# A change to a kernel

A Trainium2 kernel in Tile for eight cores. Each change is traced through the code before it is run; then its result is given, and at the end why.

## The inputs

From the reference program:

~~~python
D_MODEL = 1024
BATCH = 1
SEQ = 2048
DEPTH = 1
CHUNK = 64
MEM_LEN = 256
FOX_HEADS = 8
FOX_HEAD_DIM = 64
FOX_WIDTH = FOX_HEADS * FOX_HEAD_DIM
POOL_WIDTH = D_MODEL - FOX_WIDTH
POOL_WINDOWS = (2, 4, 8, 16)
POOL_GROUPS = len(POOL_WINDOWS)
POOL_GROUP_DIM = POOL_WIDTH // POOL_GROUPS
IN_COLS = 3 * FOX_WIDTH + POOL_WIDTH + FOX_HEADS
MEM_HEADS = 4
MEM_HEAD_DIM = 128
MEM_WIDTH = MEM_HEADS * MEM_HEAD_DIM
D_FF = ((-(-8 * D_MODEL // 3) + 255) // 256) * 256
Q_BLOCK = 128
EPS = 1e-6
kernel_name = "fox_pool_hybrid_encoder"
_drawn_inputs = setup_float32
def setup_float32(seed: int = 0) -> dict:
    key = jax.random.key(0)
    ks = jax.random.split(key, 24)
    f32 = jnp.float32
    D = D_MODEL
    def nrm(k, shape, fan_in):
        return jax.random.normal(k, shape, f32) * (fan_in ** -0.5)
    def gain(k, shape):
        return 1.0 + 0.05 * jax.random.normal(k, shape, f32)
    return {
        "x": jax.random.normal(ks[0], (BATCH, SEQ, D), f32),
        "mem": jax.random.normal(ks[1], (BATCH, MEM_LEN, D), f32),
        "g_mix": gain(ks[2], (DEPTH, D)),
        "w_in": nrm(ks[3], (DEPTH, D, IN_COLS), D),
        "b_forget": 3.0 + 0.5 * jax.random.normal(ks[4], (DEPTH, FOX_HEADS), f32),
        "g_q_fox": gain(ks[5], (DEPTH, FOX_HEAD_DIM)),
        "g_k_fox": gain(ks[6], (DEPTH, FOX_HEAD_DIM)),
        "w_pool": nrm(ks[7], (DEPTH, POOL_GROUPS, POOL_GROUP_DIM, POOL_GROUP_DIM), POOL_GROUP_DIM),
        "pool_scale": gain(ks[8], (DEPTH, POOL_WIDTH)),
        "w_out": nrm(ks[9], (DEPTH, D, D), D),
        "g_mem_q": gain(ks[10], (DEPTH, D)),
        "g_mem_kv": gain(ks[11], (DEPTH, D)),
        "w_mem_q": nrm(ks[12], (DEPTH, D, MEM_WIDTH), D),
        "w_mem_kv": nrm(ks[13], (DEPTH, D, 2 * MEM_WIDTH), D),
        "g_q_mem": gain(ks[14], (DEPTH, MEM_HEAD_DIM)),
        "g_k_mem": gain(ks[15], (DEPTH, MEM_HEAD_DIM)),
        "w_mem_out": nrm(ks[16], (DEPTH, MEM_WIDTH, D), MEM_WIDTH),
        "g_ffn": gain(ks[17], (DEPTH, D)),
        "w_gate_up": nrm(ks[18], (DEPTH, D, 2 * D_FF), D),
        "w_down": nrm(ks[19], (DEPTH, D_FF, D), D_FF),
    }
def setup_float32(seed=0):
    import zlib
    import numpy as np
    out = dict(_drawn_inputs(seed))
    spreads = {}
    factors = {'g_q_fox': 6.075,
     'g_k_fox': 5.966,
     'g_mem_q': 8.0,
     'g_mem_kv': 8.0,
     'g_q_mem': 8.0,
     'g_k_mem': 8.0,
     'g_ffn': 8.0}
    for name, (base, spread) in spreads.items():
        noise = np.random.default_rng([zlib.crc32(name.encode()), seed]).standard_normal(out[name].shape)
        drawn = base * np.exp(spread * noise) if base else spread * noise
        out[name] = __import__('jax').numpy.asarray(drawn.astype(out[name].dtype))
    for name, factor in factors.items():
        out[name] = (out[name] * factor).astype(out[name].dtype)
    return out
def setup_inputs():
    return {k: jnp.asarray(v).astype(jnp.bfloat16) for k, v in setup_float32(0).items()}
~~~

## The kernel

This version passes the check below.

~~~python
import numpy as np
import ml_dtypes
import concourse.bass as bass
import concourse.tile as tile
from concourse import mybir
from concourse.kernels.custom_comms.mesh import (
    tile_mesh_allgather_device,
    tile_mesh_alltoall_device,
)
BF = mybir.dt.bfloat16
HF = mybir.dt.float16
F32 = mybir.dt.float32
ALU = mybir.AluOpType
ACT = mybir.ActivationFunctionType
AX = mybir.AxisListType
GROUPS = [list(range(8))]
EPS = 1e-6
NEG = -1.0e30
FT = 22
def input_shard_spec():
    allc = ("core_a", "core_b", "hbm")
    return {"w_mem_kv": (None, None, allc), "b_forget": (None, allc)}
def _tables():
    bf = ml_dtypes.bfloat16
    i = np.arange(128)
    ident = np.eye(128)
    mask_n = np.where(i[None, :] <= i[:, None], 0.0, NEG)
    mask_t = mask_n.T
    cb = np.concatenate([ident, mask_n, mask_t], axis=1).astype(bf)
    tri = (i[:, None] <= i[None, :]).astype(np.float32)
    cf = np.concatenate([tri, np.ones((128, 128))], axis=1).astype(np.float32)
    band = np.zeros((8, 128, 3, 128))
    for c in range(8):
        w = (2, 4, 8, 16)[c // 2]
        t = i[None, :]
        s = i[:, None]
        inside = (s <= t) & (s > t - w)
        band[c, :, 0] = inside / w - (s == t)
        band[c, :, 1] = (s - 128 > t - w) / w
        band[c, :, 2] = inside / np.minimum(t + 1, w) - (s == t)
    return cb, cf, band.astype(np.float16), ident.astype(np.float16)
def kernel(tc, ins, outs):
    nc = tc.nc
    out = outs[0][0]
    x = ins["x"][0]
    cb_np, cf_np, band_np, id_np = _tables()
    cb_d = nc.inline_tensor(cb_np, name="cb")
    id_d = nc.inline_tensor(id_np, name="idh")
    cf_d = nc.inline_tensor(cf_np, name="cf")
    band_d = nc.inline_tensor(band_np, name="band")
    land = [nc.dram_tensor(f"land{i}", [8 * 128, 1024], BF) for i in range(2)]
    pid = nc.partition_id()
    GU0, T0, R0, W0 = 0, 65536, 90112, 135168
    MQ0, MO0, AA0 = 151552, 159744, 167936
    with (
        tc.tile_pool(name="big", bufs=1) as big,
        tc.tile_pool(name="cst", bufs=1) as cst,
        tc.tile_pool(name="main", bufs=1) as mp,
        tc.tile_pool(name="sm", bufs=3) as sm,
        tc.tile_pool(name="ps", bufs=2, space=bass.MemoryType.PSUM) as ps,
    ):
        nc.scalar.preload_act_table_set("natural_log_exp_and_others")
        def bank(name, tag="m"):
            return ps.tile([128, 512], F32, tag=tag, name=name)
        def tbank(name, dt=HF, tag="m"):
            return ps.tile([128, 1024], dt, tag=tag, name=name)
        winb = big.tile([128, 8, 258], BF, offset=T0 + 18048, name="winb")
        win = big.tile([128, 8, 258], HF, offset=R0 + 10240, name="win")
        w_in = ins["w_in"][0].rearrange("(k p) c -> p k c", p=128)
        cb = cst.tile([128, 3, 128], BF, name="cbt")
        nc.sync.dma_start(out=cb[:], in_=cb_d[:, :].rearrange("p (a b) -> p a b", a=3))
        gr = cst.tile([38, 128], BF, name="gr")
        row = 0
        for nm, n in (("g_mix", 8), ("g_mem_q", 8), ("g_mem_kv", 8), ("g_ffn", 8), ("pool_scale", 4), ("g_q_mem", 1), ("g_k_mem", 1)):
            eng = nc.sync if row == 0 else nc.gpsimd
            eng.dma_start(out=gr[row : row + n, :], in_=ins[nm][0].rearrange("(k p) -> k p", p=128))
            row += n
        for j in range(4):
            nc.scalar.dma_start(
                out=winb[:, :, j * 64 : (j + 1) * 64],
                in_=w_in[:, :, bass.ds(pid * 64 + j * 512, 64)],
            )
        with nc.allow_non_contiguous_dma("forget column"):
            nc.scalar.dma_start(
                out=winb[:, :, 256:257], in_=w_in[:, :, bass.ds(pid + 2048, 1)]
            )
        xT = [big.tile([128, 8, 256], BF, offset=GU0 + 32768 + 4096 * n, name=f"xT{n}") for n in range(8)]
        for n in range(8):
            nc.sync.dma_start_transpose(out=xT[n][:], in_=x[n * 256 : (n + 1) * 256, :])
        gk2 = cst.tile([128, 2, 64], BF, name="gk2")
        nc.gpsimd.dma_start(out=gk2[:, 0, :], in_=ins["g_q_fox"][:, :].to_broadcast([128, 64]))
        nc.gpsimd.dma_start(out=gk2[:, 1, :], in_=ins["g_k_fox"][:, :].to_broadcast([128, 64]))
        identh = cst.tile([128, 128], HF, name="identh")
        nc.gpsimd.dma_start(out=identh[:], in_=id_d[:, :])
        cf = big.tile([128, 256], F32, offset=R0 + 31136, name="cft")
        nc.gpsimd.dma_start(out=cf[:], in_=cf_d[:, :])
        bfg = cst.tile([128, 1], BF, name="bfg")
        with nc.allow_non_contiguous_dma("broadcast scalar"):
            nc.gpsimd.dma_start(out=bfg[:], in_=ins["b_forget"][:, :].to_broadcast([128, 1]))
        band = cst.tile([128, 3, 128], HF, name="bandt")
        nc.gpsimd.dma_start(out=band[:], in_=band_d[bass.ds(pid, 1)].rearrange("o p a b -> p (o a) b"))
        gB = [big.tile([128, 1024], BF, offset=R0 + 32768 + 2048 * n, name=f"gB{n}") for n in range(2)]
        for n, nm in enumerate(("g_mem_q", "g_ffn")):
            nc.gpsimd.dma_start(out=gB[n][:], in_=ins[nm][:, :].to_broadcast([128, 1024]))
        ident, mask_n, mask_t = cb[:, 0, :], cb[:, 1, :], cb[:, 2, :]
        tri, ones = cf[:, 0:128], cf[:, 128:256]
        neg_half = cst.tile([128, 16], F32, name="neg_half")
        nc.vector.memset(neg_half[:], -0.5)
        ones_b = cst.tile([128, 2], BF, name="ones_b")
        nc.vector.memset(ones_b[:], 1.0)
        gt = cst.tile([128, 40], F32, name="gt")
        gp = tbank("gp", BF)
        nc.tensor.transpose(gp[:, 0:8], gr[0:8, :], ident[0:8, 0:8])
        nc.vector.tensor_copy(gt[:, 0:8], gp[:, 0:8])
        for k in range(8):
            nc.vector.tensor_scalar(win[:, k, 0:257], winb[:, k, 0:257], gt[:, k : k + 1], None, op0=ALU.mult)
        gp2 = tbank("gp2", BF)
        nc.tensor.transpose(gp2[:, 0:38], gr[:], ident[0:38, 0:38])
        nc.vector.tensor_copy(gt[:, 8:38], gp2[:, 8:38])
        gfox = cst.tile([128, 64], F32, name="gfox")
        nc.vector.scalar_tensor_tensor(gfox[:], gk2[:, 0, :], 0.125, gk2[:, 1, :], op0=ALU.mult, op1=ALU.mult)
        gmem = cst.tile([128, 1], F32, name="gmem")
        nc.vector.scalar_tensor_tensor(gmem[:], gt[:, 36:37], 128.0 ** -0.5, gt[:, 37:38], op0=ALU.mult, op1=ALU.mult)
        bfg32 = cst.tile([128, 1], F32, name="bfg32")
        nc.vector.tensor_copy(bfg32[:], bfg[:])
        kts, qts, v1s, pzs, qns, kns = [], [], [], [], [], []
        for ch in range(4):
            kts.append(big.tile([128, 512], HF, offset=R0 + 18464 + 1024 * ch, name=f"kt{ch}"))
            qts.append(big.tile([128, 512], HF, offset=AA0 + 1024 * ch, name=f"qt{ch}"))
            v1s.append(big.tile([128, 4, 66], HF, offset=R0 + 22560 + 544 * ch, name=f"v1{ch}"))
            pzs.append(big.tile([128, 4, 128], HF, offset=R0 + 24736 + 1024 * ch, name=f"pz{ch}"))
            qns.append(big.tile([128, 4, 72], HF, offset=R0 + 28832 + 576 * ch, name=f"qn{ch}"))
            nc.gpsimd.memset(v1s[ch][:, :, 64:66], 1.0)
            nc.gpsimd.memset(pzs[ch][:, :, 0:64], 0.0)
            nc.gpsimd.memset(qns[ch][:, :, 64:67], 64.0)
        for n in range(2):
            kns.append(big.tile([128, 4, 72], HF, offset=T0 + 15616 + 576 * n, name=f"kn{n}"))
            nc.gpsimd.memset(kns[n][:, :, 67:69], 64.0)
        cats = [big.tile([128, 128], HF, offset=T0 + 17536 + 256 * n, name=f"cat{n}") for n in range(2)]
        for n in range(2):
            nc.gpsimd.memset(cats[n][:, 64:128], 0.0)
        lsum = cst.tile([128, 16], F32, name="lsum")
        nc.vector.memset(lsum[:], 0.0)
        lsg = cst.tile([128, 16], F32, name="lsg")
        zcur = {}
        def p1_tile(i):
            ch, j = i // 4, i % 4
            if j == 0:
                zcur[ch] = big.tile([128, 4, 264], F32, tag="zs", offset=T0 + 4096, bufs=2, name="zs")
            zs = zcur[ch]
            xi = xT[i // 2][:, :, (i % 2) * 128 : (i % 2 + 1) * 128]
            sq = big.tile([128, 8, 128], BF, offset=T0, bufs=2, tag="sq", name="sq")
            nc.scalar.activation(sq[:], xi, ACT.Square)
            zp = bank("zp")
            for k in range(8):
                nc.tensor.matmul(zp[:, 0:257], lhsT=xi[:, k, :], rhs=win[:, k, 0:257], start=(k == 0), stop=(k == 7))
            for k in range(8):
                nc.tensor.matmul(zp[:, 257:258], lhsT=sq[:, k, :], rhs=ones_b[:, 0:1], start=(k == 0), stop=(k == 7))
            nc.any.tensor_copy(zs[:, j, 0:258], zp[:, 0:258])
        def p1_fin(ch):
            t0 = ch * 4
            zs, kn, qn = zcur[ch], kns[ch % 2], qns[ch]
            qk2 = big.tile([128, 4, 128], F32, tag="qk2", offset=T0 + 12544, name="qk2")
            nc.scalar.activation(qk2[:], zs[:, :, 0:128], ACT.Square)
            st = sm.tile([128, 3, 4], F32, tag="st", name="st")
            ss = sm.tile([128, 4, 2], F32, tag="ssz", name="ssz")
            nc.vector.reduce_sum(ss[:], qk2[:].rearrange("p j (a d) -> p j a d", a=2), axis=AX.X)
            nc.vector.tensor_scalar(st[:, 2, :], zs[:, :, 257], 1.0 / 1024, EPS, op0=ALU.mult, op1=ALU.add)
            em = sm.tile([128, 4], F32, tag="em", name="em")
            nc.vector.tensor_scalar(em[:], st[:, 2, :], EPS, None, op0=ALU.mult)
            for a in range(2):
                nc.vector.scalar_tensor_tensor(st[:, a, :], ss[:, :, a], 1.0 / 64, em[:], op0=ALU.mult, op1=ALU.add)
            rr = sm.tile([128, 3, 4], F32, tag="rr", name="rr")
            nc.gpsimd.tensor_tensor(rr[:].rearrange("p a b -> p (a b)"), st[:].rearrange("p a b -> p (a b)"), neg_half[:, 0:12], op=ALU.pow)
            kf = big.tile([128, 4, 64], F32, tag="kf", offset=T0 + 14592, name="kf")
            nc.gpsimd.tensor_tensor(kf[:], zs[:, :, 64:128], gfox[:].unsqueeze(1).to_broadcast([128, 4, 64]), op=ALU.mult)
            def rb(a):
                return rr[:, a, :].unsqueeze(2).to_broadcast([128, 4, 64])
            fz = sm.tile([128, 4], F32, tag="fz", name="fz")
            nc.vector.tensor_mul(fz[:], zs[:, :, 256], rr[:, 2, :])
            nc.vector.tensor_scalar(fz[:], fz[:], bfg32[:], None, op0=ALU.add)
            nc.vector.tensor_mul(qn[:, :, 0:64], zs[:, :, 0:64], rb(0))
            nc.vector.tensor_mul(kn[:, :, 0:64], kf[:], rb(1))
            fa = sm.tile([128, 4], F32, tag="fa", name="fa")
            nc.vector.scalar_tensor_tensor(fa[:], fz[:], -1.0, fz[:], op0=ALU.mult, op1=ALU.min)
            nc.scalar.activation(fa[:], fa[:], ACT.Exp)
            nc.scalar.activation(fa[:], fa[:], ACT.Ln, bias=1.0)
            nc.vector.scalar_tensor_tensor(lsg[:, t0 : t0 + 4], fz[:], 0.0, fa[:], op0=ALU.min, op1=ALU.subtract)
            for j in range(4):
                i = t0 + j
                if i:
                    nc.vector.tensor_add(lsum[:, i : i + 1], lsum[:, i - 1 : i], lsg[:, i - 1 : i])
            cp = bank("cp")
            nc.tensor.matmul(cp[:, 0:4], lhsT=tri, rhs=lsg[:, t0 : t0 + 4], start=True, stop=False)
            nc.tensor.matmul(cp[:, 0:4], lhsT=ones, rhs=lsum[:, t0 : t0 + 4], start=False, stop=True)
            ncs = sm.tile([128, 4], F32, tag="ncs", name="ncs")
            nc.vector.tensor_scalar(ncs[:], cp[:, 0:4], -1.0 / 64, None, op0=ALU.mult)
            for m in range(3):
                nc.vector.tensor_copy(kn[:, :, 64 + m], ncs[:])
                if m < 2:
                    nc.vector.tensor_sub(ncs[:], ncs[:], kn[:, :, 64 + m])
            kp = tbank("kp")
            for j in range(4):
                nc.tensor.transpose(kp[0:67, 512 + j * 128 : 640 + j * 128], qn[:, j, 0:67], identh[:])
            for j in range(4):
                nc.tensor.transpose(kp[0:69, j * 128 : (j + 1) * 128], kn[:, j, 0:69], identh[:])
            nc.vector.tensor_copy(qts[ch][0:67, :], kp[0:67, 512:1024])
            nc.vector.tensor_copy(kts[ch][0:69, :], kp[0:69, 0:512])
            nc.gpsimd.tensor_tensor(v1s[ch][:, :, 0:64], zs[:, :, 128:192], rb(2), op=ALU.mult)
            nc.gpsimd.tensor_tensor(pzs[ch][:, :, 64:128], zs[:, :, 192:256], rb(2), op=ALU.mult)
        sends, recvs = [], []
        for s in range(2):
            sends.append(big.tile([128, 8, 128], HF, offset=R0 + 14368 + 2048 * s, name=f"send{s}"))
            recvs.append(mp.tile([128, 8, 128], HF, name=f"recv{s}"))
        mxs, q2s, pcs, ops = {}, {}, {}, {}
        def nch(i):
            return i // 4 + 1
        def width(i, c):
            return min(i + 1 - c * 4, 4)
        def pass1(i, c):
            if c == 0:
                mxs[i] = sm.tile([128, 4], F32, tag="mx", name="mx")
            n = width(i, c)
            s1 = bank("s1", "a")
            last = c == nch(i) - 1
            nc.tensor.matmul(s1[:, 0 : n * 128], lhsT=qts[i // 4][0:67, i % 4 * 128 : i % 4 * 128 + 128], rhs=kts[c][0:67, 0 : n * 128], start=True, stop=not last)
            if last:
                nc.tensor.matmul(s1[:, (n - 1) * 128 : n * 128], lhsT=ident, rhs=mask_n, start=False, stop=True)
            nc.vector.reduce_max(mxs[i][:, c : c + 1], s1[:, 0 : n * 128], axis=AX.X)
        def rowmax(i):
            mx = mxs.pop(i)
            qn, j = qns[i // 4], i % 4
            nm = mx[:, 0:1]
            if nch(i) > 1:
                nm = sm.tile([128, 1], F32, tag="nm", name="nm")[:]
                nc.vector.tensor_reduce(nm, mx[:, 0 : nch(i)], axis=AX.X, op=ALU.max)
            nc.vector.tensor_scalar(qn[:, j, 67:68], nm, -1.0 / 64, None, op0=ALU.mult)
            nc.vector.scalar_tensor_tensor(qn[:, j, 68:69], nm, -1.0 / 64, qn[:, j, 67:68], op0=ALU.mult, op1=ALU.subtract)
        def q2(i):
            q2p = tbank("q2p")
            nc.tensor.transpose(q2p[0:69, 0:128], qns[i // 4][:, i % 4, 0:69], identh[:])
            q2s[i] = big.tile([128, 128], HF, tag="q2", offset=T0 + 16768, bufs=3, name="q2")
            nc.vector.tensor_copy(q2s[i][0:69, :], q2p[0:69, 0:128])
        def pass2(i, c):
            n = width(i, c)
            s2 = bank("s2", "b")
            for j in range(n):
                sl = s2[:, j * 128 : (j + 1) * 128]
                diag = c * 4 + j == i
                nc.tensor.matmul(sl, lhsT=kts[c][0:69, j * 128 : (j + 1) * 128], rhs=q2s[i][0:69, :], start=True, stop=not diag)
                if diag:
                    nc.tensor.matmul(sl, lhsT=ident, rhs=mask_t, start=False, stop=True)
            pc = big.tile([128, 512], HF, offset=AA0 + 4096, bufs=3, tag="pc", name="pc")
            nc.scalar.activation(pc[:, 0 : n * 128], s2[:, 0 : n * 128], ACT.Exp)
            pcs[i, c] = pc
        def pv(i, c):
            if c == 0:
                ops[i] = bank("op", "o")
            pc = pcs.pop((i, c))
            for j in range(width(i, c)):
                nc.tensor.matmul(ops[i][:, 0:65], lhsT=pc[:, j * 128 : (j + 1) * 128], rhs=v1s[c][:, j, 0:65], start=(c + j == 0), stop=(c * 4 + j == i))
        def fin(i):
            op, cat = ops.pop(i), cats[i % 2]
            rl = sm.tile([128, 1], F32, tag="rl", name="rl")
            nc.vector.reciprocal(rl[:], op[:, 64:65])
            nc.vector.tensor_scalar(cat[:, 0:64], op[:, 0:64], rl[:], None, op0=ALU.mult)
            cp2 = op[:, 128:256]
            nc.tensor.matmul(cp2, lhsT=pzs[i // 4][:, i % 4, :], rhs=band[:, 2 if i == 0 else 0, :], start=True, stop=False)
            if i:
                nc.tensor.matmul(cp2, lhsT=pzs[(i - 1) // 4][:, (i - 1) % 4, :], rhs=band[:, 1, :], start=False, stop=False)
            nc.tensor.matmul(cp2, lhsT=cat[:], rhs=identh[:], start=False, stop=True)
            nc.any.tensor_copy(sends[i // 8][:, i % 8, :], cp2)
        def attention(i):
            nxt = nch(i + 1) if i < 15 else 0
            for c in range(max(nch(i), nxt)):
                if c < nch(i):
                    pass2(i, c)
                if c < nxt:
                    pass1(i + 1, c)
                if 0 < c <= nch(i):
                    pv(i, c - 1)
            if i < 15:
                rowmax(i + 1)
            if (i, nch(i) - 1) in pcs:
                pv(i, nch(i) - 1)
            if i < 15:
                q2(i + 1)
            fin(i)
        gu = [big.tile([128, 8, 2, 512 if f < 20 else 256], BF, offset=GU0 + f * 4096, name=f"gu{f}") for f in range(0, FT, 4)]
        wc = big.tile([128, 8, 1024], HF, offset=W0, name="wc")
        wop = big.tile([128, 4, 1024], BF, offset=MO0, name="wop")
        wef = big.tile([128, 4, 1024], HF, offset=MQ0, name="wef")
        wpl = big.tile([128, 4, 128], BF, offset=T0 + 22176, name="wpl")
        def load_mid():
            w_out = ins["w_out"][0]
            nc.sync.dma_start(out=wop[:], in_=w_out[512:1024, :].rearrange("(g p) c -> p g c", p=128))
            nc.sync.dma_start(out=wpl[:], in_=ins["w_pool"][0].rearrange("g p d -> p g d"))
            nc.gpsimd.dma_start(out=wc[0:64, :, :], in_=w_out[0:512, :].rearrange("(r p) c -> p r c", p=64))
        def fold_pool():
            tp = tbank("tp", BF)
            for g in range(4):
                nc.tensor.transpose(tp[:, g * 128 : (g + 1) * 128], wpl[:, g, :], ident)
            wps = big.tile([128, 4, 128], HF, offset=T0 + 23200, name="wps")
            for g in range(4):
                nc.vector.tensor_scalar(wps[:, g, :], tp[:, g * 128 : (g + 1) * 128], gt[:, 32 + g : 33 + g], None, op0=ALU.mult)
            for g in range(4):
                for hf in range(2):
                    ep = bank("ep")
                    nc.tensor.matmul(ep[:], lhsT=wps[:, g, :], rhs=wop[:, g, hf * 512 : (hf + 1) * 512], start=True, stop=True)
                    nc.scalar.copy(wef[0:64, g, hf * 512 : (hf + 1) * 512], ep[0:64, :])
                    nc.scalar.copy(wc[64:128, 2 * g + 1, hf * 512 : (hf + 1) * 512], ep[64:128, :])
            nc.sync.dma_start(out=wc[64:128, 0:8:2, :], in_=wef[0:64, :, :])
        kvs = sm.tile([128, 2, 128], HF, tag="kvs", bufs=1, name="kvs")
        kva = big.tile([128, 8, 256], HF, offset=R0 + 38400, name="kva")
        mkt = big.tile([128, 4, 256], HF, offset=R0 + 43008, name="mkt")
        def mem_load():
            wkvb = big.tile([128, 8, 128], BF, offset=R0 + 4096, name="wkvb")
            wkv = big.tile([128, 8, 128], HF, offset=AA0 + 7168, name="wkv")
            nc.sync.dma_start(out=wkvb[:], in_=ins["w_mem_kv"][0].rearrange("(k p) c -> p k c", p=128))
            mts = []
            for m in range(2):
                mt = big.tile([128, 1024], BF, offset=R0 + 2048 * m, name=f"mt{m}")
                nc.sync.dma_start(out=mt[:], in_=ins["mem"][0, m * 128 : (m + 1) * 128, :])
                mts.append(mt)
            return (wkv, wkvb), mts
        def rstd(ss, n, scale, tag):
            t = sm.tile([128, 4], F32, tag=tag + "t", bufs=2, name=tag + "t")
            nc.vector.tensor_scalar(t[:, 0:n], ss, scale, EPS, op0=ALU.mult, op1=ALU.add)
            r = sm.tile([128, 4], F32, tag=tag + "r", bufs=2, name=tag + "r")
            nc.gpsimd.tensor_tensor(r[:, 0:n], t[:, 0:n], neg_half[:, 0:n], op=ALU.pow)
            return r
        def mem_kv(wkv, mts):
            wkv, wkvb = wkv
            for k in range(8):
                nc.gpsimd.tensor_scalar(wkv[:, k, :], wkvb[:, k, :], gt[:, 16 + k : 17 + k], None, op0=ALU.mult)
            mT = big.tile([128, 2, 1024], BF, offset=R0 + 6144, name="mT")
            for m in range(2):
                junk = big.tile([128, 8, 128], BF, tag="sq", bufs=2, offset=T0, name="junk")
                ss = sm.tile([128, 1], F32, tag="ssm", bufs=2, name="ssm")
                nc.scalar.activation(junk[:].rearrange("p a b -> p (a b)"), mts[m][:], ACT.Square, accum_out=ss[:])
                r = rstd(ss[:], 1, 1.0 / 1024, "rm")
                mp_ = tbank("mp_", BF)
                for k in range(8):
                    nc.tensor.transpose(mp_[:, k * 128 : (k + 1) * 128], mts[m][:, k * 128 : (k + 1) * 128], ident)
                nc.vector.tensor_copy(mT[:, m, :], mp_[:])
                zb = bank("zb")
                for k in range(8):
                    nc.tensor.matmul(zb[:, 0:128], lhsT=mT[:, m, k * 128 : (k + 1) * 128], rhs=wkv[:, k, :], start=(k == 0), stop=(k == 7))
                nc.vector.tensor_scalar(kvs[:, m, :], zb[:, 0:128], r[:, 0:1], None, op0=ALU.mult)
            tile_mesh_allgather_device(tc, kva[:], kvs[:].rearrange("p a b -> p (a b)"), "R P F -> S P R F", replica_groups=GROUPS, stream="kv")
        def mem_keys():
            for m in range(2):
                src = kva[:, 0:4, m * 128 : (m + 1) * 128]
                sq = mp.tile([128, 4, 128], F32, tag="p2", bufs=2, name="sqk")
                nc.vector.tensor_mul(sq[:], src, src)
                ss = sm.tile([128, 4], F32, tag="ssk", bufs=2, name="ssk")
                nc.vector.reduce_sum(ss[:], sq[:], axis=AX.X)
                r = rstd(ss[:], 4, 1.0 / 128, "rk")
                mkn = mp.tile([128, 4, 128], HF, tag="m5", bufs=2, name="mkn")
                tp = tbank("tpk")
                for hh in range(4):
                    nc.vector.tensor_scalar(mkn[:, hh, :], src[:, hh, :], r[:, hh : hh + 1], None, op0=ALU.mult)
                    nc.tensor.transpose(tp[:, hh * 128 : (hh + 1) * 128], mkn[:, hh, :], identh[:])
                nc.vector.tensor_scalar(mkt[:, :, m * 128 : (m + 1) * 128], tp[:, 0:512].rearrange("p (h m) -> p h m", h=4), gmem[:], None, op0=ALU.mult)
        wq = big.tile([128, 8, 512], BF, offset=MQ0, name="wq")
        wmo = big.tile([128, 4, 1024], BF, offset=MO0, name="wmo")
        def load_late():
            nc.sync.dma_start(out=wq[:], in_=ins["w_mem_q"][0].rearrange("(k p) c -> p k c", p=128))
            nc.sync.dma_start(out=wmo[:], in_=ins["w_mem_out"][0].rearrange("(k p) c -> p k c", p=128))
        def load_gu():
            src = ins["w_gate_up"][0].rearrange("(k p) c -> p k c", p=128)
            for f in range(0, 22, 4):
                w = min(4, 22 - f) * 128
                for half in range(2):
                    c0 = half * 2816 + f * 128
                    nc.sync.dma_start(out=gu[f // 4][:, :, half, :], in_=src[:, :, c0 : c0 + w])
        wd = [None] * FT
        def load_wd():
            src = ins["w_down"][0].rearrange("(f p) c -> p f c", p=128)
            a = big.tile([128, 16, 1024], BF, offset=R0, name="wda")
            b = big.tile([128, 6, 1024], BF, offset=W0, name="wdb")
            for f in range(0, 16, 4):
                nc.sync.dma_start(out=a[:, f : f + 4, :], in_=src[:, f : f + 4, :])
            nc.sync.dma_start(out=b[:], in_=src[:, 16:22, :])
            for f in range(FT):
                wd[f] = a[:, f, :] if f < 16 else b[:, f - 16, :]
        def norm_T(h, g):
            hn = mp.tile([128, 1024], HF, tag="p2", bufs=2, name="hn")
            ss = sm.tile([128, 1], F32, tag="ssh", bufs=2, name="ssh")
            nc.scalar.activation(hn[:], h[:], ACT.Square, accum_out=ss[:])
            r = rstd(ss[:], 1, 1.0 / 1024, "rh")
            hn2 = mp.tile([128, 1024], HF, tag="hb", bufs=2, name="hn2")
            nc.vector.scalar_tensor_tensor(hn2[:], h[:], r[:, 0:1], g[:], op0=ALU.mult, op1=ALU.mult)
            tp = tbank("tph")
            for k in range(8):
                nc.tensor.transpose(tp[:, k * 128 : (k + 1) * 128], hn2[:, k * 128 : (k + 1) * 128], identh[:])
            hT = mp.tile([128, 8, 128], HF, tag="hT", bufs=2, name="hT")
            nc.vector.tensor_copy(hT[:].rearrange("p a b -> p (a b)"), tp[:])
            return hT
        def chain(s):
            xo = mp.tile([128, 1024], BF, tag="hb", bufs=2, name="xo")
            nc.sync.dma_start(out=xo[:], in_=x[bass.ds(pid * 128 + s * 1024, 128), :])
            h = mp.tile([128, 1024], F32, tag="h", bufs=2, name="h")
            for hf in range(2):
                wo = bank("wo")
                for r in range(8):
                    nc.tensor.matmul(wo[:], lhsT=recvs[s][:, r, :], rhs=wc[:, r, hf * 512 : (hf + 1) * 512], start=(r == 0), stop=(r == 7))
                nc.vector.tensor_add(h[:, hf * 512 : (hf + 1) * 512], wo[:], xo[:, hf * 512 : (hf + 1) * 512])
            hT = norm_T(h, gB[0])
            mq = bank("mq")
            for k in range(8):
                nc.tensor.matmul(mq[:], lhsT=hT[:, k, :], rhs=wq[:, k, :], start=(k == 0), stop=(k == 7))
            sq = mp.tile([128, 4, 128], F32, tag="p2", bufs=2, name="sqq")
            nc.scalar.activation(sq[:].rearrange("p a b -> p (a b)"), mq[:], ACT.Square)
            ss = sm.tile([128, 4], F32, tag="ssq", bufs=2, name="ssq")
            nc.vector.reduce_sum(ss[:], sq[:], axis=AX.X)
            r = rstd(ss[:], 4, 1.0 / 128, "rq")
            mqn = mp.tile([128, 4, 128], HF, tag="m5", bufs=2, name="mqn")
            tp = tbank("tpq")
            for hh in range(4):
                nc.vector.tensor_scalar(mqn[:, hh, :], mq[:, hh * 128 : (hh + 1) * 128], r[:, hh : hh + 1], None, op0=ALU.mult)
                nc.tensor.transpose(tp[:, hh * 128 : (hh + 1) * 128], mqn[:, hh, :], identh[:])
            mqT = mp.tile([128, 4, 128], HF, tag="m5", bufs=2, name="mqT")
            nc.vector.tensor_copy(mqT[:].rearrange("p a b -> p (a b)"), tp[:, 0:512])
            pm = mp.tile([128, 4, 256], HF, tag="p2", bufs=2, name="pm")
            sums = sm.tile([128, 4], F32, tag="sums", bufs=2, name="sums")
            for h2 in range(2):
                sc = bank("sc")
                for u in range(2):
                    nc.tensor.matmul(sc[:, u * 256 : (u + 1) * 256], lhsT=mqT[:, 2 * h2 + u, :], rhs=mkt[:, 2 * h2 + u, :], start=True, stop=True)
                nmx = sm.tile([128, 2], F32, tag="nmx", bufs=2, name="nmx")
                nc.vector.tensor_reduce(nmx[:], sc[:].rearrange("p (u m) -> p u m", u=2), axis=AX.X, op=ALU.max, negate=True)
                for u in range(2):
                    nc.scalar.activation(pm[:, 2 * h2 + u, :], sc[:, u * 256 : (u + 1) * 256], ACT.Exp, bias=nmx[:, u : u + 1], accum_out=sums[:, 2 * h2 + u : 2 * h2 + u + 1])
            rs = sm.tile([128, 4], F32, tag="rs", bufs=2, name="rs")
            nc.vector.reciprocal(rs[:], sums[:])
            tp = tbank("tpp")
            for hh in range(4):
                nc.vector.tensor_scalar(pm[:, hh, :], pm[:, hh, :], rs[:, hh : hh + 1], None, op0=ALU.mult)
                for m in range(2):
                    nc.tensor.transpose(tp[:, (hh * 2 + m) * 128 : (hh * 2 + m + 1) * 128], pm[:, hh, m * 128 : (m + 1) * 128], identh[:])
            pT = mp.tile([128, 8, 128], HF, tag="p2", bufs=2, name="pT")
            nc.vector.tensor_copy(pT[:].rearrange("p a b -> p (a b)"), tp[:])
            mo = bank("mo")
            for hh in range(4):
                for m in range(2):
                    nc.tensor.matmul(mo[:, hh * 128 : (hh + 1) * 128], lhsT=kva[:, 4 + hh, m * 128 : (m + 1) * 128], rhs=pT[:, hh * 2 + m, :], start=(m == 0), stop=(m == 1))
            moT = mp.tile([128, 4, 128], HF, tag="m5", bufs=2, name="moT")
            nc.scalar.copy(moT[:].rearrange("p a b -> p (a b)"), mo[:])
            for hf in range(2):
                wo = bank("wo2")
                for hh in range(4):
                    nc.tensor.matmul(wo[:], lhsT=moT[:, hh, :], rhs=wmo[:, hh, hf * 512 : (hf + 1) * 512], start=(hh == 0), stop=(hh == 3))
                nc.vector.tensor_add(h[:, hf * 512 : (hf + 1) * 512], wo[:], h[:, hf * 512 : (hf + 1) * 512])
            return h, norm_T(h, gB[1])
        def ffn_up(s, hT):
            if s == 0:
                aT = big.tile([128, FT, 128], HF, offset=AA0, name="actA")
            else:
                aT = big.tile([128, FT, 128], HF, offset=R0 + 32768, name="actB")
            for f0 in range(0, FT, 4):
                nf = min(4, FT - f0)
                g, u = bank("fg", "a"), bank("fu", "b")
                for j in range(nf):
                    for half, dst in enumerate((g, u)):
                        for k in range(8):
                            nc.tensor.matmul(dst[:, j * 128 : (j + 1) * 128], lhsT=gu[f0 // 4][:, k, half, j * 128 : (j + 1) * 128], rhs=hT[:, k, :], start=(k == 0), stop=(k == 7))
                w = nf * 128
                th = big.tile([128, 512], F32, tag="th", bufs=2, offset=AA0 + 5632, name="th")
                nc.scalar.activation(th[:, 0:w], g[:, 0:w], ACT.Tanh, scale=0.5)
                tg = big.tile([128, 512], HF, tag="tg", offset=AA0 + 9728, name="tg")
                nc.vector.scalar_tensor_tensor(tg[:, 0:w], th[:, 0:w], 1.0, g[:, 0:w], op0=ALU.add, op1=ALU.mult)
                nc.vector.scalar_tensor_tensor(aT[:, f0 : f0 + nf, :].rearrange("p a b -> p (a b)"), tg[:, 0:w], 0.5, u[:, 0:w], op0=ALU.mult, op1=ALU.mult)
            return aT
        def ffn_down(s, h, aT):
            ot = mp.tile([128, 1024], BF, tag="hb", bufs=2, name="ot")
            for hf in range(2):
                o = bank("fo", "o")
                for f in range(FT):
                    nc.tensor.matmul(o[:], lhsT=aT[:, f, :], rhs=wd[f][:, hf * 512 : (hf + 1) * 512], start=(f == 0), stop=(f == FT - 1))
                nc.vector.tensor_add(ot[:, hf * 512 : (hf + 1) * 512], o[:], h[:, hf * 512 : (hf + 1) * 512])
            tile_mesh_allgather_device(tc, land[s][:, :].rearrange("(r p) c -> p r c", r=8), ot[:], "R P F -> S P R F", replica_groups=GROUPS, stream=f"o{s}")
            nc.sync.dma_start(out=out[s * 1024 : (s + 1) * 1024, :], in_=land[s][:, :])
        for i in range(4):
            p1_tile(i)
        p1_fin(0)
        wkv, mts = mem_load()
        load_mid()
        for i in range(4, 8):
            p1_tile(i)
        p1_fin(1)
        pass1(0, 0)
        rowmax(0)
        q2(0)
        for i in range(8):
            attention(i)
            p1_tile(8 + i)
            if i % 4 == 3:
                p1_fin(2 + i // 4)
        tile_mesh_alltoall_device(tc, recvs[0][:], sends[0][:], replica_groups=GROUPS, stream="a0")
        for i in range(8, 16):
            attention(i)
        tile_mesh_alltoall_device(tc, recvs[1][:], sends[1][:], replica_groups=GROUPS, stream="a1")
        mem_kv(wkv, mts)
        fold_pool()
        load_late()
        load_gu()
        mem_keys()
        hA, hTA = chain(0)
        hB, hTB = chain(1)
        load_wd()
        aA = ffn_up(0, hTA)
        ffn_down(0, hA, aA)
        aB = ffn_up(1, hTB)
        ffn_down(1, hB, aB)
~~~

## The check

Each version is built for the chip and then run in the instruction-level simulator with its race detector on. The run must end, and the outputs must be finite and agree with the reference within bounds. A version can fail by a data race, a semaphore race, a deadlock, NaN or inf, wrong values, a read of memory that it has not written, or a refusal by the build. The simulator fills memory that was never written with NaN and refuses most reads of bytes that still belong to an earlier tile. Tile gives a tile its slot at its first write; tiles of one tag take their slots in the order in which the code first writes them, while other ready work may be reordered; a deadlock over slots is found when the kernel is built. The race detector takes semaphore waits and drains, with what follows from them, as order. Queue order serves between TensorE's matmuls and transposes, except in the row-tile case below; on another engine it does not order a compute instruction's write after an earlier compute instruction's read, whatever the distance. It also counts as data races, when nothing orders them, two engines on one PSUM bank and 32-partition quadrant, reads included; two matmuls from different row tiles of one tiling mode into one bank and quadrant; and two Pool instructions in which different Q7 cores both read or both write the same 16 partitions, the cores being counted from each operand's start partition. A wait on an engine's compute instruction covers its earlier compute instructions. Most reads of SBUF or PSUM bytes last written under another tensor's name are refused, padding included.

## Change 1, to the kernel above

~~~diff
--- before.py
+++ after.py
@@ -121,6 +121,7 @@
         nc.vector.scalar_tensor_tensor(gfox[:], gk2[:, 0, :], 0.125, gk2[:, 1, :], op0=ALU.mult, op1=ALU.mult)
         gmem = cst.tile([128, 1], F32, name="gmem")
         nc.vector.scalar_tensor_tensor(gmem[:], gt[:, 36:37], 128.0 ** -0.5, gt[:, 37:38], op0=ALU.mult, op1=ALU.mult)
+        mark = cst.tile([128, 1], F32, name="mark")
         bfg32 = cst.tile([128, 1], F32, name="bfg32")
         nc.vector.tensor_copy(bfg32[:], bfg[:])
         kts, qts, v1s, pzs, qns, kns = [], [], [], [], [], []
@@ -171,9 +172,10 @@
             for a in range(2):
                 nc.vector.scalar_tensor_tensor(st[:, a, :], ss[:, :, a], 1.0 / 64, em[:], op0=ALU.mult, op1=ALU.add)
             rr = sm.tile([128, 3, 4], F32, tag="rr", name="rr")
-            nc.gpsimd.tensor_tensor(rr[:].rearrange("p a b -> p (a b)"), st[:].rearrange("p a b -> p (a b)"), neg_half[:, 0:12], op=ALU.pow)
+            nc.scalar.activation(st[:], st[:], ACT.Ln)
+            nc.scalar.activation(rr[:], st[:], ACT.Exp, scale=-0.5)
             kf = big.tile([128, 4, 64], F32, tag="kf", offset=T0 + 14592, name="kf")
-            nc.gpsimd.tensor_tensor(kf[:], zs[:, :, 64:128], gfox[:].unsqueeze(1).to_broadcast([128, 4, 64]), op=ALU.mult)
+            nc.vector.tensor_tensor(kf[:], zs[:, :, 64:128], gfox[:].unsqueeze(1).to_broadcast([128, 4, 64]), op=ALU.mult)
             def rb(a):
                 return rr[:, a, :].unsqueeze(2).to_broadcast([128, 4, 64])
             fz = sm.tile([128, 4], F32, tag="fz", name="fz")
@@ -206,8 +208,8 @@
                 nc.tensor.transpose(kp[0:69, j * 128 : (j + 1) * 128], kn[:, j, 0:69], identh[:])
             nc.vector.tensor_copy(qts[ch][0:67, :], kp[0:67, 512:1024])
             nc.vector.tensor_copy(kts[ch][0:69, :], kp[0:69, 0:512])
-            nc.gpsimd.tensor_tensor(v1s[ch][:, :, 0:64], zs[:, :, 128:192], rb(2), op=ALU.mult)
-            nc.gpsimd.tensor_tensor(pzs[ch][:, :, 64:128], zs[:, :, 192:256], rb(2), op=ALU.mult)
+            nc.vector.tensor_tensor(v1s[ch][:, :, 0:64], zs[:, :, 128:192], rb(2), op=ALU.mult)
+            nc.vector.tensor_tensor(pzs[ch][:, :, 64:128], zs[:, :, 192:256], rb(2), op=ALU.mult)
         sends, recvs = [], []
         for s in range(2):
             sends.append(big.tile([128, 8, 128], HF, offset=R0 + 14368 + 2048 * s, name=f"send{s}"))
@@ -295,7 +297,9 @@
             w_out = ins["w_out"][0]
             nc.sync.dma_start(out=wop[:], in_=w_out[512:1024, :].rearrange("(g p) c -> p g c", p=128))
             nc.sync.dma_start(out=wpl[:], in_=ins["w_pool"][0].rearrange("g p d -> p g d"))
-            nc.gpsimd.dma_start(out=wc[0:64, :, :], in_=w_out[0:512, :].rearrange("(r p) c -> p r c", p=64))
+            late = nc.gpsimd.tensor_copy(mark[:], xT[7][:, 7, 0:1])
+            with tc.issue_after(late.ins):
+                nc.gpsimd.dma_start(out=wc[0:64, :, :], in_=w_out[0:512, :].rearrange("(r p) c -> p r c", p=64))
         def fold_pool():
             tp = tbank("tp", BF)
             for g in range(4):
@@ -323,16 +327,20 @@
                 nc.sync.dma_start(out=mt[:], in_=ins["mem"][0, m * 128 : (m + 1) * 128, :])
                 mts.append(mt)
             return (wkv, wkvb), mts
-        def rstd(ss, n, scale, tag):
+        def rstd(ss, n, scale, tag, pool=False):
             t = sm.tile([128, 4], F32, tag=tag + "t", bufs=2, name=tag + "t")
             nc.vector.tensor_scalar(t[:, 0:n], ss, scale, EPS, op0=ALU.mult, op1=ALU.add)
             r = sm.tile([128, 4], F32, tag=tag + "r", bufs=2, name=tag + "r")
-            nc.gpsimd.tensor_tensor(r[:, 0:n], t[:, 0:n], neg_half[:, 0:n], op=ALU.pow)
+            if pool:
+                nc.gpsimd.tensor_tensor(r[:, 0:n], t[:, 0:n], neg_half[:, 0:n], op=ALU.pow)
+            else:
+                nc.scalar.activation(t[:, 0:n], t[:, 0:n], ACT.Ln)
+                nc.scalar.activation(r[:, 0:n], t[:, 0:n], ACT.Exp, scale=-0.5)
             return r
         def mem_kv(wkv, mts):
             wkv, wkvb = wkv
             for k in range(8):
-                nc.gpsimd.tensor_scalar(wkv[:, k, :], wkvb[:, k, :], gt[:, 16 + k : 17 + k], None, op0=ALU.mult)
+                nc.any.tensor_scalar(wkv[:, k, :], wkvb[:, k, :], gt[:, 16 + k : 17 + k], None, op0=ALU.mult)
             mT = big.tile([128, 2, 1024], BF, offset=R0 + 6144, name="mT")
             for m in range(2):
                 junk = big.tile([128, 8, 128], BF, tag="sq", bufs=2, offset=T0, name="junk")
@@ -384,11 +392,11 @@
             nc.sync.dma_start(out=b[:], in_=src[:, 16:22, :])
             for f in range(FT):
                 wd[f] = a[:, f, :] if f < 16 else b[:, f - 16, :]
-        def norm_T(h, g):
+        def norm_T(h, g, pool):
             hn = mp.tile([128, 1024], HF, tag="p2", bufs=2, name="hn")
             ss = sm.tile([128, 1], F32, tag="ssh", bufs=2, name="ssh")
             nc.scalar.activation(hn[:], h[:], ACT.Square, accum_out=ss[:])
-            r = rstd(ss[:], 1, 1.0 / 1024, "rh")
+            r = rstd(ss[:], 1, 1.0 / 1024, "rh", pool)
             hn2 = mp.tile([128, 1024], HF, tag="hb", bufs=2, name="hn2")
             nc.vector.scalar_tensor_tensor(hn2[:], h[:], r[:, 0:1], g[:], op0=ALU.mult, op1=ALU.mult)
             tp = tbank("tph")
@@ -397,16 +405,21 @@
             hT = mp.tile([128, 8, 128], HF, tag="hT", bufs=2, name="hT")
             nc.vector.tensor_copy(hT[:].rearrange("p a b -> p (a b)"), tp[:])
             return hT
-        def chain(s):
-            xo = mp.tile([128, 1024], BF, tag="hb", bufs=2, name="xo")
+        states = {}
+        def load_res(s):
+            xo = big.tile([128, 1024], BF, offset=R0 + 2048 * s, name=f"xo{s}")
             nc.sync.dma_start(out=xo[:], in_=x[bass.ds(pid * 128 + s * 1024, 128), :])
+            return xo
+        def chain(s, xo):
             h = mp.tile([128, 1024], F32, tag="h", bufs=2, name="h")
             for hf in range(2):
                 wo = bank("wo")
                 for r in range(8):
                     nc.tensor.matmul(wo[:], lhsT=recvs[s][:, r, :], rhs=wc[:, r, hf * 512 : (hf + 1) * 512], start=(r == 0), stop=(r == 7))
                 nc.vector.tensor_add(h[:, hf * 512 : (hf + 1) * 512], wo[:], xo[:, hf * 512 : (hf + 1) * 512])
-            hT = norm_T(h, gB[0])
+            yield
+            hT = norm_T(h, gB[0], s == 1)
+            yield
             mq = bank("mq")
             for k in range(8):
                 nc.tensor.matmul(mq[:], lhsT=hT[:, k, :], rhs=wq[:, k, :], start=(k == 0), stop=(k == 7))
@@ -414,7 +427,7 @@
             nc.scalar.activation(sq[:].rearrange("p a b -> p (a b)"), mq[:], ACT.Square)
             ss = sm.tile([128, 4], F32, tag="ssq", bufs=2, name="ssq")
             nc.vector.reduce_sum(ss[:], sq[:], axis=AX.X)
-            r = rstd(ss[:], 4, 1.0 / 128, "rq")
+            r = rstd(ss[:], 4, 1.0 / 128, "rq", s == 1)
             mqn = mp.tile([128, 4, 128], HF, tag="m5", bufs=2, name="mqn")
             tp = tbank("tpq")
             for hh in range(4):
@@ -422,6 +435,7 @@
                 nc.tensor.transpose(tp[:, hh * 128 : (hh + 1) * 128], mqn[:, hh, :], identh[:])
             mqT = mp.tile([128, 4, 128], HF, tag="m5", bufs=2, name="mqT")
             nc.vector.tensor_copy(mqT[:].rearrange("p a b -> p (a b)"), tp[:, 0:512])
+            yield
             pm = mp.tile([128, 4, 256], HF, tag="p2", bufs=2, name="pm")
             sums = sm.tile([128, 4], F32, tag="sums", bufs=2, name="sums")
             for h2 in range(2):
@@ -441,6 +455,7 @@
                     nc.tensor.transpose(tp[:, (hh * 2 + m) * 128 : (hh * 2 + m + 1) * 128], pm[:, hh, m * 128 : (m + 1) * 128], identh[:])
             pT = mp.tile([128, 8, 128], HF, tag="p2", bufs=2, name="pT")
             nc.vector.tensor_copy(pT[:].rearrange("p a b -> p (a b)"), tp[:])
+            yield
             mo = bank("mo")
             for hh in range(4):
                 for m in range(2):
@@ -452,7 +467,8 @@
                 for hh in range(4):
                     nc.tensor.matmul(wo[:], lhsT=moT[:, hh, :], rhs=wmo[:, hh, hf * 512 : (hf + 1) * 512], start=(hh == 0), stop=(hh == 3))
                 nc.vector.tensor_add(h[:, hf * 512 : (hf + 1) * 512], wo[:], h[:, hf * 512 : (hf + 1) * 512])
-            return h, norm_T(h, gB[1])
+            yield
+            states[s] = h, norm_T(h, gB[1], s == 1)
         def ffn_up(s, hT):
             if s == 0:
                 aT = big.tile([128, FT, 128], HF, offset=AA0, name="actA")
@@ -497,19 +513,28 @@
             p1_tile(8 + i)
             if i % 4 == 3:
                 p1_fin(2 + i // 4)
+            if i == 4:
+                mem_kv(wkv, mts)
+            if i == 6:
+                fold_pool()
+                load_late()
         tile_mesh_alltoall_device(tc, recvs[0][:], sends[0][:], replica_groups=GROUPS, stream="a0")
+        mem_keys()
+        xos = [load_res(0), load_res(1)]
+        chA = chain(0, xos[0])
         for i in range(8, 16):
             attention(i)
+            if i == 8:
+                load_gu()
+            else:
+                next(chA, None)
+        for _ in chA:
+            pass
         tile_mesh_alltoall_device(tc, recvs[1][:], sends[1][:], replica_groups=GROUPS, stream="a1")
-        mem_kv(wkv, mts)
-        fold_pool()
-        load_late()
-        load_gu()
-        mem_keys()
-        hA, hTA = chain(0)
-        hB, hTB = chain(1)
+        for _ in chain(1, xos[1]):
+            pass
         load_wd()
-        aA = ffn_up(0, hTA)
-        ffn_down(0, hA, aA)
-        aB = ffn_up(1, hTB)
-        ffn_down(1, hB, aB)
+        aA = ffn_up(0, states[0][1])
+        ffn_down(0, states[0][0], aA)
+        aB = ffn_up(1, states[1][1])
+        ffn_down(1, states[1][0], aB)
~~~

### Trace

1. Hunks in order.
 - `mark`: [128,1] F32 in `cst`, with no reader.
 - `p1_fin`: `rr` comes from ACT Ln then Exp; `kf`, `v1s`, `pzs` products move from Pool to DVE.
 - `load_mid`: a Pool copy of `xT[7]` into `mark`, then the cast DMA into `wc[0:64]` under `issue_after`.
 - `rstd`: gains `pool`; default is Ln/Exp on ACT. `wkv` scaling goes to `nc.any`.
 - `norm_T`: gains `pool`. `xo` leaves tag `hb` for R0 + 2048*s. `chain` becomes a generator with five yields, storing into `states`.
 - Main: `mem_kv` moves to i=4, `fold_pool`/`load_late` to i=6, `mem_keys` and `load_res` to after a0, `load_gu` to after attention(8); chain 0 is interleaved with attention 9..15.

2. Ln/Exp. `nc.scalar.activation(st[:], st[:], ACT.Ln)` then `scale=-0.5` Exp gives st^-0.5. All 12 columns of `st` are written before: column 2 by `tensor_scalar`, columns 0 and 1 by the loop. All are positive because EPS itself (column 2) or EPS times a positive mean (columns 0 and 1) is added. The preloaded set `natural_log_exp_and_others` holds both functions. The Trainium skill's ScalarE page measures exp at up to 165 ULP, about 2e-5 relative, far below the fp16 rounding of `qn` and `kn`. Values in `rstd` are mean squares plus EPS, also positive. In-place `t` is an ordinary tracked dependency. Closed.

3. DVE products. `kf` is F32 from `zs` and broadcast `gfox`; `v1s` columns 0:64 and `pzs` columns 64:128 are HF in SBUF. All operands start at partition 0, so no quadrant mismatch arises. The Pool memsets fill the other columns 64:66 and 0:64, so both sets of bytes are still written. Closed.

4. `mark`. `xT[7][:, 7, 0:1]` is written by the transpose DMA for n=7, before the copy in program order. Pool reads SBUF and writes F32; legal. The DMA into `wc` casts BF to HF from Pool, where casting belongs. The extra edge only puts the DMA behind the `mark` copy, which needs `xT[7]` and nothing from `wc` or later work, so no cycle forms. `mark` costs a few bytes, at most one padded slot, while `xo` leaves a tag whose 2048-byte size stays.

5. `nc.any.tensor_scalar` on `wkv`: SBUF in, SBUF out, scalar `gt[:, 16+k]`. `gt[:, 8:38]` is filled from `gp2`, and rows 16..23 are g_mem_kv. Either DVE or ACT can take it. Closed.

6. `mem_kv` at i=4. `mts` at R0..R0+4096, `wkvb` to R0+6144, `mT` R0+6144..10240; `win` begins at R0+10240 and is still read by `p1_tile(13..15)`. No overlap. `wkv` is AA0+7168..9216, after `pc` (AA0+4096..7168). `junk` uses tag `sq`, first written between the `sq` of tile 12 and that of tile 13; each is short-lived. `kva` R0+38400..42496 lies beyond `gB` (ending R0+36864), and no earlier tile uses it. Stream "kv" now precedes a0 on all cores alike, under a separate stream name. The helper's body is left out.

7. Could the remote traffic of "kv" meet a transpose of `xT`? Tile serializes transposes against remote-DMA sends on the sending core. For arriving writes: the `wkvb` and `mts` loads follow the eight transposes on SP, but issue order proves no completion. The Trainium skill calls this overlap a hardware hang, under a cycle condition. On each core, `attention(4)` and twelve earlier `p1_tile` calls precede it in code, so overlap with transposes issued at the start is very unlikely; this is not a proof.

8. `fold_pool` at i=6. `wop` and `wpl` come from `load_mid`; `wef` occupies MQ0..MQ0+8192. The DMA `wc[64:128, 0:8:2, :]` reads `wef`, then `wq` takes MQ0 and `wmo` takes MO0 on their releases. `wps` is T0+23200..24224, free of `zs`, `kn` and `cats`. PSUM tag `m`: `tp`, then eight `ep` in turn; `tp` is done once `wps` is written. No wait loop.

9. `load_res`: `xo0` R0..2048 and `xo1` R0+2048..4096 replace `mt0` and `mt1`, whose last readers are in `mem_kv`. Each `xo` is fully written by its DMA before `chain` reads it under its own name. `wda` at R0 comes after chain 1 in code. Closed.

10. `load_gu` after attention(8). `gu` f=0: GU0..16384, f=4: to 32768, f=8: to 49152, f=12: to 65536, f=16: T0..T0+16384, f=20: T0+16384..24576. f=8 and f=12 replace `xT`, last read by `p1_tile(15)` at i=7. f=16 covers `sq`, `zs`, `qk2`, `kf` and part of `kns`, last read in `p1_fin(3)`. f=20 covers `q2` (T0+16768..17536) and `cats` (T0+17536..18048), which attention 9..15 still uses.

11. Does f=20 overwrite `cats` or block `q2`? A tile is given its slot at first write, and the slot is free only when overlapping tiles are released. `cats` has accessors until `fin(15)`, so `gu20` cannot take its bytes earlier. `q2(10)` and later are allocated while `gu20` holds no slot, and other ready work may be reordered past its DMA. After `fin(15)`, `cats` and the last `q2` are released and f=20 goes. f=20 is the last in the loop on SP, so f=0..16 are not behind it. If the builder enforced code order between different tags at overlapping offsets, `gu20` → `cats` → `fin(15)` → `q2` → `gu20` would be a cycle. The stated order binds only tiles of one tag, so the cycle does not follow from it; this is the main uncertainty.

12. Later SP users: chain 0 and chain 1 issue no DMA on SP, `xos` precede `load_gu`, and `load_wd` and the output stores of `ffn_down` follow both chains. Even a1 needs `fin(15)`, the same event f=20 waits for. No new cycle.

13. Chain 0 trips. i=9 runs the `wo` piece, i=10 norm_T, i=11 `mq`..`mqT`, i=12 scores..`pT`, i=13 `mo`/`wo2`, i=14 the final norm and `states[0]`, i=15 returns None through the default. `for _ in chA` then runs nothing. No `m` bank is live across a yield: `wo`, `tph`, `mq` with `tpq`, `sc`, `tpp`, `mo`, `wo2` all finish inside pieces, at most two together. The `q2p` of attention interleaves in the same code order.

14. SBUF across yields: `h` (2 slots), `hT` (2), `mqT` in `m5` (2), `pT` in `p2` (2). In `p2`, `pm` and `pT` coexist as two. Chain 1 starts after chain 0 ends: `hT` of A's final norm stays, B's first takes the other slot, and B's final takes that one after B's `mq` matmuls. No shortage.

15. Inputs of piece 1: `recvs[0]` from a0, `wc` from steps 4 and 8, `xo0`. a0 needs only `sends[0]`, finished by `fin(7)`, so a PE stall on it cannot hold up a peer's a0. `mkt` comes through `mem_keys` and `kva` from the allgather in `mem_kv`, both in code before piece 4. `ffn_up` reads `states[0]` and `states[1]`, both set by exhausted generators.

16. Weighing. No value, initialization or legality fault was found. The riskiest new access is `gu20`'s DMA over `q2` and `cats`; the slot wait on `cats`, read last in `fin(15)` by `lhsT=cat[:]`, closes it. A builder deadlock there is the leading alternative; the transpose overlap of step 7 is remote. The forecast is a pass.

Verdict before the run: it passes the check (chance of passing: 73 in 100).

### Result

The version deadlocked.

~~~text
concourse.bass_interp.DeadlockException: Deadlock detected!
Tile wdb_2085 (needed by I-2090, InstDMACopy from kernel.py::392) is waiting for a slot of tag 'offset=135168 bytes=12288 bufs=1 align_bytes=32' of pool 'big' (bufs=1); live tiles on the bytes of that tag's free slots: wc_244.
Tile gu20_243 (needed by I-1334, InstDMACopy from kernel.py::384) is waiting for a slot of tag 'offset=81920 bytes=8192 bufs=1 align_bytes=32' of pool 'big' (bufs=1); live tiles on the bytes of that tag's free slots: cat0_227, cat1_228.
Tile wda_2084 (needed by I-2086, InstDMACopy from kernel.py::391) is waiting for a slot of tag 'offset=90112 bytes=32768 bufs=1 align_bytes=32' of pool 'big' (bufs=1); live tiles on the bytes of that tag's free slots: kt0_191, kt1_199, kt2_207, kt3_215, pz2_210, pz3_218, qn3_219, send1_236, v10_193, v11_201, v12_209, v13_217, xo1_1267.
Tile tph_1483 (needed by I-1484, InstMatmult from kernel.py::404) is waiting for a slot of tag 'm' of pool 'ps' (bufs=2); all of that tag's slots are held by q2p_1382, q2p_1462.
If the tiles on a line above must be live at the same time, raise bufs= for their tag or give some of them another tag.
If tiles on the same bytes must be live at the same time, give one of them other bytes, for example with offset= or a larger ring window.
Core 0, ins I-1385, InstTensorCopy from kernel.py::245 deadlocked waiting for instruction I-1334, InstDMACopy from kernel.py::384 to start in instruction I-1385
Core 0, ins I-1415, InstMatmult from kernel.py::252 deadlocked waiting for instruction I-1385, InstTensorCopy from kernel.py::245 to complete in instruction I-1415
Core 0, ins I-1416, InstMatmult from kernel.py::252 deadlocked waiting for instruction I-1385, InstTensorCopy from kernel.py::245 to complete in instruction I-1416
Core 0, ins I-1416, InstMatmult from kernel.py::252 deadlocked waiting for instruction I-1415, InstMatmult from kernel.py::252 to start in instruction I-1416
[cut]
~~~

## Trying a fix

Step 11's conditional cycle is real: I-1334 is gu20's DMA, held by cat0_227 and cat1_228; I-1385 is the `q2` copy awaiting it. Overlapping offset tiles keep first-write order across tags. Only f=20 must move behind attention(15); the tph, wda and wdb lines likely follow.

~~~diff
--- before.py
+++ after.py
@@ -376,7 +376,7 @@
             nc.sync.dma_start(out=wq[:], in_=ins["w_mem_q"][0].rearrange("(k p) c -> p k c", p=128))
             nc.sync.dma_start(out=wmo[:], in_=ins["w_mem_out"][0].rearrange("(k p) c -> p k c", p=128))
-        def load_gu():
+        def load_gu(fs):
             src = ins["w_gate_up"][0].rearrange("(k p) c -> p k c", p=128)
-            for f in range(0, 22, 4):
+            for f in fs:
                 w = min(4, 22 - f) * 128
                 for half in range(2):
@@ -526,5 +526,5 @@
             attention(i)
             if i == 8:
-                load_gu()
+                load_gu(range(0, 20, 4))
             else:
                 next(chA, None)
@@ -532,4 +532,5 @@
             pass
         tile_mesh_alltoall_device(tc, recvs[1][:], sends[1][:], replica_groups=GROUPS, stream="a1")
+        load_gu((20,))
         for _ in chain(1, xos[1]):
             pass
~~~

The last `q2` and both `cats` have all their uses ahead of gu20's first write, so no later tile on its bytes is needed to free them. The five earlier pieces end at T0+16384, below `q2`, and their old users end with `p1_fin(3)`. No bytes or slots are added, and `ffn_up` still follows every load. A race around the earlier kv exchange, hidden by the deadlock, is the main remaining risk. Chance of passing: 82 in 100.

The patched version passed the check.

The pass confirms that moving f=20 alone removes the deadlock; nothing was run on a chip. The patch cures the fault for the check. It gives up no overlap of that load with attention 9 to 15: `gu20` shares bytes with both `cats`, which are last used in `fin(14)` and `fin(15)`, so its load could not start before `fin(15)` wherever it stands. "must move behind attention(15)" is too strict: by the first-write rule, a place after attention(14) in the code, where `q2(15)` is first written, should also serve, though no run tested it. The race around the earlier kv exchange, which the forecast named as the main remaining risk, was not reported in this run.

## Why change 1 failed

The rule is a settled point of Tile, not a line of the message: tiles placed by offset that overlap keep their first writes in program order, even under different tags, and each waits for the last use of the tiles written earlier on its bytes. Before change 1, `load_gu()` stood after all sixteen attentions, so no `q2` was first written after `gu20`.

On a chip. The build stops while the instructions are being ordered, so no program exists and nothing reaches a chip.

The trace in hindsight. Step 11 went wrong. It wrote down the very cycle, but set against it "`q2(10)` and later are allocated while `gu20` holds no slot" and "The stated order binds only tiles of one tag, so the cycle does not follow from it", and left it as the main uncertainty. Freedom to reorder other work was taken, unchecked, to cover tiles that share bytes. That `gu20` is last in its DMA loop did not help, since the blocked work was the `q2` copy.

Step 12's "No new cycle" rested on the same reading. Step 16 repeated the error by letting the wait on the cats close the risk; that wait is half of the cycle.

The overlap of remote writes with transposes that step 7 left open was not named by the message; the patched version keeps that call at i == 4, and its pass does not settle the question. Step 10 omitted the dead tail of `kns[1]` (T0+16384 to T0+16768) and the dead `winb`, `wpl` and `wps` under `gu20`.

To carry over. When a load into a tile at a fixed offset is moved earlier in the code, list every tile on those bytes that is first written after it. If the load waits for a tile whose last use depends on one of them, expect a slot deadlock, even when the tags differ.
